# A change to a kernel

A Trainium2 kernel in raw Bass. Each change is traced through the code before it is run; then its result is given, and at the end why.

## The inputs

From the reference program:

~~~python
D_MODEL = 1024
BATCH = 1
SEQ = 128
DEPTH = 2
DEC_BATCH = 1
DEC_SEQ = 256
PAST_LEN = 128
GRID_W = 64
Q_BLOCK = 128
EPS = 1e-6
ROPE_THETA = 10000.0
N_EVEN = (DEPTH + 1) // 2
N_ODD = DEPTH // 2
N_MOD = 6
HY_DIM = D_MODEL // 2
HY_ORDER = 2
FILT_EMB = 33
FILT_BANDS = (FILT_EMB - 1) // 2
FILT_HIDDEN = 64
HY_MIN_DECAY = math.log(1e-2) / 1.5
HY_MAX_DECAY = math.log(1e-2) / 0.3
GQA_HEADS = 8
GQA_KV_HEADS = 2
GQA_HEAD_DIM = 64
GQA_Q = GQA_HEADS * GQA_HEAD_DIM
GQA_KV = GQA_KV_HEADS * GQA_HEAD_DIM
EVEN_IN = (HY_ORDER + 1) * HY_DIM + GQA_Q + 2 * GQA_KV
EVEN_OUT = HY_DIM + GQA_Q
MLA_HEADS = 16
MLA_NOPE_DIM = 64
MLA_ROPE_DIM = 32
MLA_QK_DIM = MLA_NOPE_DIM + MLA_ROPE_DIM
MLA_V_DIM = 64
MLA_Q_RANK = 256
MLA_KV_RANK = 128
ODD_IN = MLA_Q_RANK + MLA_KV_RANK + MLA_ROPE_DIM
ODD_OUT = MLA_HEADS * MLA_V_DIM
N_EXPERTS = 16
N_GROUPS = 4
EXPERTS_PER_GROUP = N_EXPERTS // N_GROUPS
TOP_K = 2
D_EXPERT = 256
~~~

The reference program's inputs, by name, type and shape:

~~~text
x_prompt: float32 [1, 128, 1024]
x_sample: float32 [1, 256, 1024]
cache_gqa_k: float32 [1, 1, 128, 2, 64]
cache_gqa_v: float32 [1, 1, 128, 2, 64]
cache_mla_ckv: float32 [1, 1, 128, 128]
cache_mla_krope: float32 [1, 1, 128, 32]
c: float32 [1, 1024]
c_ctx: float32 [1024]
norm_mix: float32 [2, 1024]
norm_ffn: float32 [2, 1024]
w_mod: float32 [2, 1024, 6144]
b_mod: float32 [2, 6144]
ev_w_in: float32 [1, 1024, 2304]
ev_conv_w: float32 [1, 3, 1536]
ev_conv_b: float32 [1, 1536]
ev_filt_w1: float32 [1, 33, 64]
ev_filt_b1: float32 [1, 64]
ev_filt_w2: float32 [1, 64, 64]
ev_filt_b2: float32 [1, 64]
ev_filt_w3: float32 [1, 64, 2048]
ev_filt_b3: float32 [1, 2048]
ev_filt_freq: float32 [1, 64]
ev_hy_bias: float32 [1, 2, 512]
ev_q_norm: float32 [1, 64]
ev_k_norm: float32 [1, 64]
ev_w_out: float32 [1, 1024, 1024]
od_w_in: float32 [1, 1024, 416]
od_q_lora_norm: float32 [1, 256]
od_kv_lora_norm: float32 [1, 128]
od_w_uq: float32 [1, 256, 1536]
od_w_ukv: float32 [1, 128, 2048]
od_q_norm: float32 [1, 96]
od_k_norm: float32 [1, 96]
od_w_out: float32 [1, 1024, 1024]
router_w: float32 [1024, 16]
router_bias: float32 [16]
moe_w_gate: float32 [2, 16, 1024, 256]
moe_w_up: float32 [2, 16, 1024, 256]
moe_w_down: float32 [2, 16, 256, 1024]
~~~

## The kernel

This version passes the check below. Parts that the changes do not touch are left out, as marked.

~~~python
import math
from contextlib import ExitStack
import numpy as np
import concourse.bass as bass
from concourse import mybir
F32 = mybir.dt.float32
ALU = mybir.AluOpType
ACT = mybir.ActivationFunctionType
AXX = mybir.AxisListType.X
P = 128
D = 1024
KT = D // P
NPR, NSA, PAST = 128, 256, 128
T = NPR + NSA
NT = T // P
GRP = [0, 1, 1]
EPS = 1e-6
HY = D // 2
NCH = HY // P
HID, EMB = 64, 33
QH, KVH, HD = 8, 2, 64
MH, NOPE, ROPE, VD = 16, 64, 32, 64
QK = NOPE + ROPE
QR, KVR = 256, 128
ODD_IN = QR + KVR + ROPE
HG = 4
NE, DE, NG, EPG = 16, 256, 4, 4
GRID_W = 64
RING = 9
PIECE = 2048
HALF = 64
NPAIR = NE // 2
NOVER = 11
NMAIN = NE * HALF
NROWS = NMAIN + NOVER * HALF
EARLY = [(0, 0), (0, 1), (1, 0), (1, 1), (0, 2)]
OVER_SLOT = (0, 1, 4)
TWO_PI_A = 6.28125
TWO_PI_B = float(np.float32(np.round((2 * math.pi - TWO_PI_A) * 2**20) / 2**20))
TWO_PI_C = float(2 * math.pi - TWO_PI_A - TWO_PI_B)
ROUNDER = 1.5 * 2.0**23
SIN_MAX = 3.1415925
SH1, SC1, G1, SH2, SC2, G2 = range(6)
def halves(*vectors):
    return [(l, v, half) for l, v in vectors for half in range(2)]
CHUNKS = {
# ... lines 47 to 52 left out
MODA_ORDER = [(0, 0), (0, 1), (1, 0), (1, 1)]
MLA_NORM_STEPS = 12
MLA_NORM_AT = {1: (0,), 2: (1,), 3: (2,), 4: (3,), 7: (4,), 8: (8,), 9: (9,), 10: (10,), 11: (11,)}
GQA_AHEAD, MLA_AHEAD = 4, 3
GQA_AT = {3 + 3 * (i - GQA_AHEAD): i for i in range(GQA_AHEAD, len(CHUNKS["gqa"]) + 1)}
MLA_AT = {(i - MLA_AHEAD, 3): i for i in range(MLA_AHEAD, len(CHUNKS["mla"]) + 1)}
XT_BANKS, GU_BANKS, MT_BANKS, Y_BANKS = (0, 1), (2, 3), (4, 5), (6, 7)
def shape_constants():
# ... lines 61 to 63 left out
    c["slots"] = np.tile(np.arange(P), (P, 1))
# ... lines 65 to 75 left out
    def odd_dft(n):
        j = np.arange(n)[:, None]
        f = np.arange(n)[None, :]
        a = np.pi * ((2 * f + 1) * j % (4 * n)) / (2 * n)
        return np.cos(a), np.sin(a)
# ... lines 81 to 96 left out
    def rope(width):
        half, npair = width // 2, width // 4
        fr = 10000.0 ** (-np.arange(npair) / npair)
        t = np.arange(NSA)
        co, si = [], []
        for pos in (t // GRID_W, t % GRID_W):
            a = pos[:, None] * fr[None, :]
            co += [np.cos(a), np.cos(a)]
            si += [-np.sin(a), np.sin(a)]
        both = np.stack([np.concatenate(co, 1), np.concatenate(si, 1)], 1)
        return both.reshape(2, P, 2, width).transpose(1, 0, 2, 3).reshape(P, 4 * width)
# ... lines 108 to 111 left out
    def __init__(self):
        self.uses = [0] * 8
        self.turn = 0
        self.jobs = {}
    def stage(self, name, count, banks=None):
        out = []
        for i in range(count):
            if banks is None:
                b = self.turn
                self.turn = (self.turn + 1) % 8
            else:
                b = banks[i % len(banks)]
            out.append((b, self.uses[b]))
            self.uses[b] += 1
        self.jobs[name] = out
    def __getitem__(self, key):
        return self.jobs[key[0]][key[1]]
def build_step(nc, d, o):
# ... lines 130 to 132 left out
    NHG = MH // HG
    B = Banks()
    BANK_S, BANK_PT, BANK_O, BANK_M = [0, 1], [2, 3], [4, 5], [6, 7]
    def mod_stage(where, i, banks=None):
        chunks = CHUNKS[where]
        if i < len(chunks):
            l, v, half = chunks[i]
            B.stage(f"mod{l}.{v}.{half}", 1, banks and [banks[i % 2]])
        if 1 <= i <= len(chunks):
            l, v, half = chunks[i - 1]
            turn = banks and [banks[(i - 1) % 2], banks[i % 2]]
            B.stage(f"modsel{l}.{v}.{half}", 2 if v in (G1, G2) else 1, turn)
    def moe_stage(l):
        B.stage(f"hT{l}.1", 6)
        B.stage(f"routerT{l}", 1)
        B.stage(f"router{l}", 1)
        B.stage(f"htok{l}", 6)
        for i in range(len(CHUNKS[f"ffn{l}"]) + 1):
            mod_stage(f"ffn{l}", i)
        B.stage(f"rank{l}", 1)
        B.stage(f"idx{l}", 1)
        B.jobs[f"moe{l}"] = list(B.uses)
# ... lines 155 to 214 left out
    def piece(name, src, *shape):
        at[name] = len(pieces)
        pieces.append([(src, 0, shape)])
    def mod_pieces(where):
        for l, v, half in CHUNKS[where]:
            c0 = v * D + half * 512
            for kh in range(2):
                w = d["w_mod"][l].rearrange("(p j) n -> p j n", j=KT)
                piece(f"mod{l}.{v}.{half}.{kh}", w[:, 4 * kh:4 * kh + 4, c0:c0 + 512], 4, 512)
    def out_pieces(l, w):
        w = w.rearrange("(j p) n -> p j n", p=P)
        for half in range(2):
            for kh in range(2):
                piece(f"out{l}.{half}.{kh}", w[:, 4 * kh:4 * kh + 4, half * 512:half * 512 + 512], 4, 512)
# ... lines 229 to 232 left out
        def part(e, kind):
            if kind == 2:
                return [(d["moe_w_down"][l, e].rearrange("(j p) n -> p j n", p=P), 0, (2, D))]
            k = slice(4 * kind, 4 * kind + 4)
            return [(gate[e, :, k, :], 0, (4, DE)), (up[e, :, k, :], 4 * DE, (4, DE))]
# ... lines 238 to 261 left out
    with ExitStack() as ctx:
        def sb(name, *shape):
            return ctx.enter_context(nc.sbuf_tensor(name, list(shape), F32))
        def sem(name):
            return ctx.enter_context(nc.semaphore(name))
# ... lines 267 to 287 left out
        pool_mark = sb("pool_mark", 1, 2)
        meta = ctx.enter_context(nc.sbuf_tensor("meta", [1, 2, 2 + NOVER], mybir.dt.int32))
        rows_in = ctx.enter_context(nc.sbuf_tensor("rows_in", [P, NPAIR], mybir.dt.int32))
        rows_over = ctx.enter_context(nc.sbuf_tensor("rows_over", [P, NOVER + 1], mybir.dt.int32))
        row_now = ctx.enter_context(nc.sbuf_tensor("row_now", [P, 1], mybir.dt.int32))
        rows_out = ctx.enter_context(nc.sbuf_tensor("rows_out", [P, 2 * NT], mybir.dt.int32))
# ... lines 294 to 305 left out
        h_rows = [nc.dram_tensor(f"h_rows{l}", [T, D], F32, kind="Internal").ap() for l in range(2)]
        y_rows = nc.dram_tensor("y_rows", [NROWS, D], F32, kind="Internal").ap()
        def view(off, *shape, parts=P):
            n = int(np.prod(shape))
            v = arena[0:parts, off:off + n]
            if len(shape) == 2:
                return v.rearrange("p (a b) -> p a b", b=shape[1])
            if len(shape) == 3:
                return v.rearrange("p (a b c) -> p a b c", b=shape[1], c=shape[2])
            if len(shape) == 4:
                return v.rearrange("p (a b c e) -> p a b c e", b=shape[1], c=shape[2], e=shape[3])
            return v
# ... lines 318 to 322 left out
        before, onesr, slots = view(4864, P), view(4992, P), view(19968, P)
# ... lines 324 to 329 left out
        H = view(0, 2, 2, NT, HY)
# ... lines 331 to 347 left out
        Y = view(13312, NT, 2, HY)
# ... lines 349 to 374 left out
        k4s = [view(4544, NT + 1, HG, QK), in_heads(flat_hT[:, NT * HG * QK:(2 * NT + 1) * HG * QK])]
        v4 = view(6080, NT + 1, HG, VD)
        q4T = view(7104, NT, HG, P, parts=QK)
        k4T = view(8640, HG, NT + 1, P, parts=QK)
        mprobs = view(10688, 2, T)
        mprobsT = view(11456, 2, 3, P)
        msq = view(12224, NT + 1, HG, QK)
        mrb = view(13760, 2, HG, ROPE)
        mtok = xn
        junk = view(12300, NT, QR + KVR)
        htok = xn
        y_of = [xn, hT[:, :, :].rearrange("p a b -> p (a b)").rearrange("p (a b) -> p a b", b=D)]
        xg = [y_of[1][:, t, :] for t in range(NT)] + [htok[:, t, :] for t in range(NT)] + [y_of[1][:, t, :] for t in range(2)]
        xg_over = y_of[1][:, 2, :]
        other_row = {"start": hT[:, :, :].rearrange("p a b -> p (a b)")[:, 0:512], "gqa": view(6144, 512),
                     "ffn0": view(19456, 512), "mla": view(19508, 512), "ffn1": view(19456, 512)}
        def modrow_of(where, i):
            return modrow[:, :] if i % 2 == 0 else other_row[where]
        ps = [ctx.enter_context(nc.psum_tensor(f"ps{b}", [P, 512], F32)) for b in range(8)]
        filled = [sem(f"filled{b}") for b in range(8)]
        drained = [sem(f"drained{b}") for b in range(8)]
        piece_full = [sem(f"piece_full{s}") for s in range(RING)]
        piece_used = sem("piece_used")
        in_cond, in_x, in_mod, in_filt, in_filt3, in_dft, in_conv, in_attn, in_mla, in_mla_w = (
            sem(n) for n in ("in_cond", "in_x", "in_mod", "in_filt", "in_filt3", "in_dft", "in_conv", "in_attn", "in_mla", "in_mla_w"))
        cond_zero, cond_ready = sem("cond_zero"), sem("cond_ready")
        ones_set = sem("ones_set")
        modrow_used = sem("modrow_used")
        moda_ready = sem("moda_ready")
        squares = sem("squares")
        meansq = sem("meansq")
        rootsq = sem("rootsq")
        xn_ready = sem("xn_ready")
        sin_arg, sin_done = sem("sin_arg"), sem("sin_done")
        esq_ready, eroot, escale_ready = sem("esq_ready"), sem("eroot"), sem("escale_ready")
        sum_ready, esq_used = sem("sum_ready"), sem("esq_used")
        spec_done = sem("spec_done")
        conv_copied, conv_done = sem("conv_copied"), sem("conv_done")
        y_ready = sem("y_ready")
        qsq_ready, qvar, qroot, qk_ready = sem("qsq_ready"), sem("qvar"), sem("qroot"), sem("qk_ready")
        negmax_ready = sem("negmax_ready")
        inv_root, qk_turned = sem("inv_root"), sem("qk_turned")
        pv_done = sem("pv_done")
        x_mixed = sem("x_mixed")
        x_done = sem("x_done")
        score_ready = sem("score_ready")
        gates_ready = sem("gates_ready")
        in_route = sem("in_route")
        per_layer = lambda name: [sem(f"{name}{l}") for l in range(2)]
        plan_sums, plan_ready, hit_ready, rows_ready = per_layer("plan_sums"), per_layer("plan_ready"), per_layer("hit_ready"), per_layer("rows_ready")
        h_stored, rows_zeroed = sem("h_stored"), sem("rows_zeroed")
        gathered = [sem(f"gathered{c}") for c in range(NPAIR)]
        early_full = [sem(f"early_full{i}") for i in range(len(EARLY))]
        over_done, over_stored = per_layer("over_done"), per_layer("over_stored")
        over_gathered, row_ready = per_layer("over_gathered"), per_layer("row_ready")
        over_full = [per_layer(f"over_full{k}") for k in "ABC"]
        over_free = [per_layer(f"over_free{k}") for k in "AB"]
        xt_full = [per_layer("xt_full_a"), per_layer("xt_full_d")]
        xt_read = [per_layer("xt_read_a"), per_layer("xt_read_d")]
        gu_full, silu_ready, mid_ready = per_layer("gu_full"), per_layer("silu_ready"), per_layer("mid_ready")
        mt_full, mt_read = per_layer("mt_full"), per_layer("mt_read")
        y_full = per_layer("y_full")
        y_read = [per_layer("y_read_a"), per_layer("y_read_d")]
        y_stored = [per_layer("y_stored_even"), per_layer("y_stored_odd")]
        y_back = [sem(f"y_back{t}") for t in range(NT)]
        lora_sq, lora_var, lora_root, lora_ready = sem("lora_sq"), sem("lora_var"), sem("lora_root"), sem("lora_ready")
        stored = sem("stored")
        def blocks_of(eng, l):
            eng.wait_ge(plan_ready[l], 1)
            return eng.value_load(meta[0:1, l, 0:1], min_val=1, max_val=NOVER)
        def ring_view(i, shape, off=0):
            s = (i % RING) * PIECE + off
            n = shape[0] * shape[1]
            return ring[:, s:s + n].rearrange("p (a b) -> p a b", b=shape[1])
        def filled_wait(eng, stage, i=0):
            b, n = B[stage, i]
            eng.wait_ge(filled[b], n + 1)
            return ps[b]
        def drained_wait(eng, stage, i=0):
            b, n = B[stage, i]
            eng.wait_ge(drained[b], n + 1)
        def drain_inc(ins, stage, i=0):
            ins.then_inc(drained[B[stage, i][0]], 1)
        def rope(eng, v, tbl, ra, rb, heads, width):
            c = width // 4
            split = lambda a: a.rearrange("p h (x y z) -> p h x y z", x=2, y=2)
            cos = tbl[:, 0, :].unsqueeze(1).broadcast_to([P, heads, width])
            sin = tbl[:, 1, :].rearrange("p (x y z) -> p x y z", x=2, y=2)
            eng.tensor_tensor(ra, v, cos, ALU.mult)
            for part in range(2):
                s = sin[:, :, part, :].unsqueeze(1).broadcast_to([P, heads, 2, c])
                eng.tensor_tensor(split(rb)[:, :, :, part, :], split(v)[:, :, :, 1 - part, :], s, ALU.mult)
            eng.drain()
            return eng.tensor_tensor(v, ra, rb, ALU.add)
        def mla_turn(eng, g, step, scr):
            nq, nkk = NT * HG, (NT + 1) * HG
            flat = lambda a: a.rearrange("p t h e -> p (t h) e")
            which, part = divmod(step - 4, 4)
            v, a, m = ((q4s[g % 2], 0, nq), (k4s[g % 2], nq, nkk))[which]
            if part == 0:
                return eng.tensor_tensor(flat(v), flat(v), statA[:, 1, a:a + m].unsqueeze(2).broadcast_to([P, m, QK]), ALU.mult)
            if part == 1:
                return eng.tensor_tensor(flat(v), flat(v), mgain[:, which, :].unsqueeze(1).broadcast_to([P, m, QK]), ALU.mult)
            t = part - 1
            return rope(eng, v[:, t, :, NOPE:QK], ropem[:, t - 1, :, :], scr[0], scr[1], HG, ROPE)
        consts_loaded = {}
        def load(eng, s, dst, src):
            eng.dma_start(dst, src).then_inc(s, 16)
            consts_loaded[s.name] = consts_loaded.get(s.name, 0) + 16
        LOADS = {"in_cond": 2, "in_x": 2, "in_mod": 11, "in_filt": 6, "in_filt3": 5, "in_mla_w": 3, "in_dft": 2, "in_conv": 2, "in_attn": 6, "in_mla": 7}
        def loaded(eng, s):
            eng.wait_ge(s, 16 * LOADS[s.name])
        block = ctx.enter_context(nc.Block())
        @block.sync
        def _(sp):
            def send(i, entry):
                if i >= RING:
                    sp.wait_ge(piece_used, i - RING + 1)
                for src, off, shape in entry:
                    sp.dma_start(ring_view(i, shape, off), src).then_inc(piece_full[i % RING], 16)
            def send_early(l):
                if l == 0:
                    for c in range(NCH):
                        drained_wait(sp, "inv1", c)
                else:
                    for t in range(NT):
                        drained_wait(sp, f"mO{NHG - 1}", t)
                for k, entry in enumerate(early[l]):
                    for src, off, shape in entry:
                        n = shape[0] * shape[1]
                        dst = early_w[:, k, off:off + n].rearrange("p (a b) -> p a b", b=shape[1])
                        sp.dma_start(dst, src).then_inc(early_full[k], 16)
            def send_over(l):
                nb = blocks_of(sp, l)
                with sp.Fori(0, nb) as b:
                    expert = sp.value_load(meta[0:1, l, bass.ds(b + 1, 1)], min_val=0, max_val=NE - 1)
                    for kh in range(2):
                        sp.wait_ge(over_free[kh][l], b + 1)
                        for w, which in enumerate(("moe_w_gate", "moe_w_up")):
                            src = d[which][l][bass.ds(expert, 1), :, :].rearrange("e (p j) n -> p (e j) n", j=KT)[:, 4 * kh:4 * kh + 4, :]
                            dst = early_w[:, OVER_SLOT[kh], 4 * DE * w:4 * DE * (w + 1)].rearrange("p (j n) -> p j n", n=DE)
                            sp.dma_start(dst, src).then_inc(over_full[kh][l], 16)
                    sp.wait_ge(over_done[l], b + 1)
                    src = d["moe_w_down"][l][bass.ds(expert, 1), :, :].rearrange("e (j p) n -> p (e j) n", p=P)
                    sp.dma_start(early_w[:, OVER_SLOT[2], :].rearrange("p (j n) -> p j n", n=D), src).then_inc(over_full[2][l], 16)
            for i, entry in enumerate(pieces):
                for l in range(2):
                    if i == at[f"moe{l}"]:
                        send_early(l)
                if i == at["after0"]:
                    send_over(0)
                if i == at["after0"] + 8:
                    sp.wait_ge(x_done, NT)
                    for j in range(2):
                        load(sp, in_mla_w, w_q[:, j, :], d["od_w_uq"][0, j * P:(j + 1) * P, :])
                    load(sp, in_mla_w, w_kv, d["od_w_ukv"][0])
                if i == 0:
                    load(sp, in_filt3, w3[0:HID, :, :], d["ev_filt_w3"][0].rearrange("k (a b) -> k a b", b=HY))
                    load(sp, in_filt3, w3[HID:HID + 1, :, :], d["ev_filt_b3"].rearrange("k (a b) -> k a b", b=HY))
                if i == 1:
                    loaded(sp, in_filt)
                    loaded(sp, in_mod)
                if i == 2:
                    load(sp, in_filt3, decay, d["decay"].rearrange("p (a b) -> p a b", b=HY))
                    load(sp, in_filt3, hybias[:, 0, :], d["ev_hy_bias"][0, 0].partition_broadcast(P))
                    load(sp, in_filt3, hybias[:, 1, :], d["ev_hy_bias"][0, 1].partition_broadcast(P))
                if i == 4:
                    load(sp, in_x, x[:, 0, :], d["x_prompt"][0])
                    load(sp, in_x, x[:, 1:NT, :], d["x_sample"][0].rearrange("(t p) n -> p t n", p=P))
                send(i, entry)
            send_over(1)
        @block.gpsimd
        def _(pool):
            pool.memset(pool_mark[:, :], 0.0)
            pool.memset(condT[:, :, :], 0.0).then_inc(cond_zero, 1)
            load(pool, in_dft, dftp, d["dft_p"].rearrange("p (a b) -> p a b", b=NPR))
            load(pool, in_dft, dfts, d["dft_s"].rearrange("p (a b c) -> p a b c", b=2, c=NSA))
            load(pool, in_attn, ropeq[:, :, :, :], d["rope_q"].rearrange("p (a b c) -> p a b c", b=2, c=HD))
            load(pool, in_attn, qkgain[:, 0, :], d["ev_q_norm"][0].partition_broadcast(P))
            load(pool, in_attn, qkgain[:, 1, :], d["ev_k_norm"][0].partition_broadcast(P))
            load(pool, in_attn, ck[:, :], d["cache_gqa_k"][0, 0].rearrange("t h e -> t (h e)"))
            load(pool, in_attn, cv[:, :], d["cache_gqa_v"][0, 0].rearrange("t h e -> t (h e)"))
            load(pool, in_attn, routb[:, :], d["router_bias"].partition_broadcast(P))
            pool.wait_ge(qk_ready, 1)
            pool.dma_start(y_rows[NMAIN:NROWS, :], d["zero_row"].partition_broadcast(NROWS - NMAIN)).then_inc(rows_zeroed, 16)
            pool.dma_start(st_k[0, 0].rearrange("t h e -> t (h e)"), qkv[:, 0, QH * HD:QH * HD + KVH * HD]).then_inc(stored, 16)
            pool.dma_start(st_v[0, 0].rearrange("t h e -> t (h e)"), qkv[:, 0, QH * HD + KVH * HD:]).then_inc(stored, 16)
            for l in range(2):
                for i in range(6):
                    drained_wait(pool, f"hT{l}.1", i)
                load(pool, in_route, before, d["before"])
                load(pool, in_route, slots, d["slots"])
                load(pool, in_route, ids[:, :], d["ids"])
                for i in range(6):
                    drained_wait(pool, f"htok{l}", i)
                pool.dma_start(h_rows[l].rearrange("(t p) n -> p t n", p=P), htok[:, :, :]).then_inc(h_stored, 16)
                pool.wait_ge(rows_zeroed, 16)
                pool.dma_start(y_rows[NROWS - 1:NROWS, :], d["zero_row"]).then_inc(over_stored[l], 16)
                pool.wait_ge(h_stored, 16 * (l + 1))
                pool.wait_ge(rows_ready[l], 1)
                for c in range(NPAIR):
                    if c >= 2 * NT:
                        pool.wait_ge(xt_full[1][l], c - 2 * NT + 1)
                    pool.indirect_dma_start(xg[c], None, h_rows[l], bass.IndirectOffsetOnAxis(ap=rows_in[:, c:c + 1], axis=0)).then_inc(
                        gathered[c], 16)
                drained_wait(pool, f"idx{l}")
                pool.wait_ge(xt_full[1][l], 3)
                pool.indirect_dma_start(xg_over, None, h_rows[l], bass.IndirectOffsetOnAxis(ap=rows_over[:, 0:1], axis=0)).then_inc(
                    over_gathered[l], 16)
                nb = blocks_of(pool, l)
                with pool.Fori(0, nb) as b:
                    pool.wait_ge(row_ready[l], b + 1)
                    pool.wait_ge(xt_full[1][l], b + (NPAIR + 1))
                    pool.tensor_tensor(pool_mark[:, :], pool_mark[:, :], pool_mark[:, :], ALU.mult)
                    pool.drain()
                    pool.indirect_dma_start(xg_over, None, h_rows[l], bass.IndirectOffsetOnAxis(ap=row_now[:, :], axis=0)).then_inc(
                        over_gathered[l], 16)
                    pool.wait_ge(over_done[l], b + 2)
                    pool.wait_ge(y_read[1][l], b + (NE + 1))
                    pool.dma_start(y_rows[bass.ds(b * HALF + NMAIN, HALF), :], ysb[0:HALF, 0, :]).then_inc(over_stored[l], 16)
                pool.wait_ge(over_stored[l], nb * 16 + 16)
                pool.tensor_tensor(pool_mark[:, :], pool_mark[:, :], pool_mark[:, :], ALU.mult)
                pool.drain()
                for c in range(2):
                    pool.wait_ge(y_stored[c][l], 16 * (NPAIR // 2))
                for t in range(NT):
                    for s in range(2):
                        pool.indirect_dma_start(y_of[s][:, t, :], None, y_rows, bass.IndirectOffsetOnAxis(ap=rows_out[:, 2 * t + s:2 * t + s + 1], axis=0)).then_inc(
                            y_back[t], 16)
                pool.wait_ge(x_done, NT * (l + 1))
                if l == 1:
                    break
                load(pool, in_mla, ckv_c, d["cache_mla_ckv"][0, 0])
                load(pool, in_mla, kr_c, d["cache_mla_krope"][0, 0])
                load(pool, in_mla, lgain[:, 0:QR], d["od_q_lora_norm"][0].partition_broadcast(P))
                load(pool, in_mla, lgain[:, QR:QR + KVR], d["od_kv_lora_norm"][0].partition_broadcast(P))
                load(pool, in_mla, mgain[:, 0, :], d["od_q_norm"][0].partition_broadcast(P))
                load(pool, in_mla, mgain[:, 1, :], d["od_k_norm"][0].partition_broadcast(P))
                load(pool, in_mla, ropem, d["rope_m"].rearrange("p (a b c) -> p a b c", b=2, c=ROPE))
                pool.wait_ge(lora_ready, 1)
                pool.dma_start(st_ckv[0, 0], um[:, 0, QR:QR + KVR]).then_inc(stored, 16)
                pool.dma_start(st_kr[0, 0], um[:, 0, QR + KVR:]).then_inc(stored, 16)
                for g in range(NHG):
                    pool.wait_ge(inv_root, g + 1)
                    for step in range(4, 8):
                        mla_turn(pool, g, step, (msq[:, 0, :, 0:ROPE], msq[:, 1, :, 0:ROPE]))
                        if step == 7:
                            pool.drain().then_inc(qk_turned, 1)
                        else:
                            pool.drain()
            pool.dma_start(y_prompt[0], x[:, 0, :]).then_inc(stored, 16)
            pool.dma_start(y_sample[0].rearrange("(t p) n -> p t n", p=P), x[:, 1:NT, :]).then_inc(stored, 16)
            pool.wait_ge(stored, 16 * 6)
        @block.tensor
        def _(pe):
            def claim(stage, i=0):
                b, n = B[stage, i]
                if n:
                    pe.wait_ge(drained[b], n)
                return ps[b]
            def fill_inc(ins, stage, i=0):
                ins.then_inc(filled[B[stage, i][0]], 1)
            def weights(name, shape):
                i = at[name]
                pe.wait_ge(piece_full[i % RING], goal[i])
                return ring_view(i, shape)
            due = [0, piece_used]
            def piece_end(count=1):
                due[0] += count
            def product(out, lhsT, rhs, **kw):
                mm = pe.matmul(out, lhsT, rhs, **kw)
                if due[0]:
                    mm.then_inc(due[1], due[0])
                    due[:] = [0, piece_used]
                return mm
            def turn(out, src):
                mm = pe.transpose(out, src, ident[:, :])
                if due[0]:
                    mm.then_inc(due[1], due[0])
                    due[:] = [0, piece_used]
                return mm
            def mod_step(where, i):
                chunks = CHUNKS[where]
                if i < len(chunks):
                    l, v, half = chunks[i]
                    name = f"mod{l}.{v}.{half}"
                    bank = claim(name)
                    if where == "start" and i == 0:
                        pe.wait_ge(ones_set, 1)
                        loaded(pe, in_mod)
                        pe.wait_ge(cond_ready, 2)
                    for kh in range(2):
                        w = weights(f"{name}.{kh}", (4, 512))
                        for g in range(4):
                            mm = product(bank[32 * g:32 * g + 32, :], condT[:, 4 * kh + g, :], w[:, g, :],
                                         start=kh == 0, stop=kh == 1 and g > 0)
                        if kh == 0:
                            mm.then_inc(piece_used, 1)
                    mm.then_inc(piece_used, 1)
                    n = 512 if v in (G1, G2) else 2
                    bias = (chunksel[:, l * 12 + 2 * v + half, :], bmod[:, :]) if n > 2 else (zero2[:, :], zero2[:, :])
                    fill_inc(product(bank[0:2, 0:n], *bias, start=False, stop=True), name)
                if 1 <= i <= len(chunks):
                    l, v, half = chunks[i - 1]
                    row = modrow_of(where, i - 1)
                    drained_wait(pe, f"mod{l}.{v}.{half}")
                    sel = f"modsel{l}.{v}.{half}"
                    if v in (G1, G2):
                        for c in range(2):
                            bank = claim(sel, c)
                            for n0 in (0, 256):
                                mm = product(bank[:, n0:n0 + 256], rowsel[:, c, :], row[:, n0:n0 + 256], start=True, stop=True)
                            fill_inc(mm, sel, c)
                    else:
                        bank = claim(sel)
                        for j in range(KT):
                            mm = product(bank[64 * half:64 * half + 64, 2 * j:2 * j + 2], row[:, j::KT], rowsel[:, :, 0], start=True, stop=True)
                        fill_inc(mm, sel)
            def norm_transposes(l, which):
                stage = f"hT{l}.{which}"
                for t in range(NT):
                    pe.wait_ge(xn_ready, (2 * l + which) * NT + t + 1)
                    for q in range(2):
                        bank = claim(stage, 2 * t + q)
                        for j in range(4):
                            mm = turn(bank[:, j * P:(j + 1) * P], xn[:, t, 4 * q + j::KT])
                        fill_inc(mm, stage, 2 * t + q)
            def out_projection(l):
                for half in range(2):
                    for i in range(NT):
                        claim(f"out{l}", half * NT + i)
                    for kh in range(2):
                        w = weights(f"out{l}.{half}.{kh}", (4, 512))
                        for t in range(NT):
                            bank = ps[B[f"out{l}", half * NT + t][0]]
                            for k in range(4):
                                mm = product(bank[:, :], hT[:, 4 * kh + k, t * P:(t + 1) * P], w[:, k, :],
                                               start=kh == 0 and k == 0, stop=kh == 1 and k == 3)
                            if kh == 1:
                                fill_inc(mm, f"out{l}", half * NT + t)
                        if kh == 0:
                            mm.then_inc(piece_used, 1)
                    piece_end()
            def attention(tag, units, heads_n, lhs_q, rhs_k, v_of):
                n = len(units)
                pT = probsT if tag == "g" else mprobsT
                pr = probs if tag == "g" else mprobs
                S, PT, O = f"{tag}S", f"{tag}PT", f"{tag}O"
                if tag != "g":
                    S, PT, O = f"mS{tag}", f"mPT{tag}", f"mO{tag}"
                for i in range(n + 3):
                    if 2 <= i <= n + 1:
                        j = i - 2
                        t, h = units[j]
                        bank = claim(PT, j)
                        drained_wait(pe, S, j)
                        for kt in range(1 if t == 0 else NT):
                            mm = turn(bank[:, kt * P:(kt + 1) * P], pr[:, j % 2, kt * P:(kt + 1) * P])
                        fill_inc(mm, PT, j)
                    if i < n:
                        t, h = units[i]
                        nk = P if t == 0 else T
                        bank = claim(S, i)
                        mm = product(bank[:, 0:nk], lhs_q(t, h), rhs_k(t, h), start=True, stop=True)
                        fill_inc(mm, S, i)
                    if i >= 3:
                        j = i - 3
                        t, h = units[j]
                        drained_wait(pe, PT, j)
                        if h == 0:
                            claim(O, t)
                        bank = ps[B[O, t][0]]
                        vs = v_of(t, h)
                        for kt, v in enumerate(vs):
                            mm = product(bank[:, h * HD:(h + 1) * HD], pT[:, j % 2, kt, :], v,
                                           start=kt == 0, stop=kt == len(vs) - 1)
                        if h == heads_n - 1:
                            fill_inc(mm, O, t)
                        else:
                            mm.then_inc(pv_done, 1)
                    if tag == "g" and i in GQA_AT:
                        mod_step("gqa", GQA_AT[i])
                    if tag != "g" and (int(tag), i) in MLA_AT:
                        mod_step("mla", MLA_AT[int(tag), i])
            def experts(l):
                nb = blocks_of(pe, l)
                for b, n in enumerate(B.jobs[f"moe{l}"]):
                    if n:
                        pe.wait_ge(drained[b], n)
                def turn_in(src, n):
                    for half in range(2):
                        if n is not None:
                            pe.wait_ge(xt_read[half][l], n)
                        for q in range(4):
                            mm = pe.transpose(ps[XT_BANKS[half]][:, q * P:(q + 1) * P], src[:, (4 * half + q) * P:(4 * half + q + 1) * P], ident[:, :])
                        mm.then_inc(xt_full[half][l], 1)
                def gate_up(kh, bank, xT, w):
                    for q in range(4):
                        k = 4 * kh + q
                        for f in range(2):
                            mm = product(bank[HALF * f:HALF * f + HALF, 0:2 * P].rearrange("p (a b) -> p a b", a=2), xT[:, k, :], w[:, :, q, P * f:P * f + P],
                                         start=k == 0, stop=k == KT - 1)
                    return mm
                def turn_mid(e, n):
                    pe.wait_ge(mid_ready[l], n)
                    mm = pe.transpose(ps[MT_BANKS[e % 2]][:, 0:P], mid[:, e % 2, :], ident[:, :])
                    mm.then_inc(mt_full[l], 1)
                def down(e, w, first_inc=None):
                    for ft in range(2):
                        for half in range(2):
                            mm = product(ps[Y_BANKS[e % 2]][HALF * half:HALF * half + HALF, :], midT[:, e % 2, HALF * ft:HALF * ft + HALF],
                                         w[:, ft, 512 * half:512 * half + 512], start=ft == 0, stop=ft == 1)
                            if ft == 0 and half == 1 and first_inc is not None:
                                mm.then_inc(first_inc, 1)
                    return mm
                def four(a):
                    return a.rearrange("p (w k n) -> p w k n", w=2, n=DE)
                def main_turn(c):
                    if c < NPAIR:
                        pe.wait_ge(gathered[c], 16 * (l + 1))
                        turn_in(xg[c], c if c else None)
                    else:
                        pe.wait_ge(over_gathered[l], 16)
                        turn_in(xg_over, c)
                def expert_weights(e, kind, shape):
                    if (e, kind) in EARLY:
                        k = EARLY.index((e, kind))
                        pe.wait_ge(early_full[k], (l + 1) * 16 * len(early[l][k]))
                        return early_w[:, k, :].rearrange("p (a b) -> p a b", b=shape[1])
                    return weights(f"w{l}.{e}.{kind}", shape)
# ... lines 805 to 818 left out
                def main_mid(e):
                    if e >= 2:
                        pe.wait_ge(mt_read[l], e - 1)
                    turn_mid(e, e + 1)
                def main_down(e):
                    pe.wait_ge(mt_read[l], e + 1)
                    if e >= 2:
                        for half in range(2):
                            pe.wait_ge(y_read[half][l], e - 1)
                    first_free = {1: over_free[0][l], 2: over_free[1][l], 3: over_done[l]}
                    w = expert_weights(e, 2, (2, D))
                    mm = down(e, w, first_free.get(e))
                    mm.then_inc(y_full[l], 1)
                    piece_end(int((e, 2) not in EARLY))
# ... lines 833 to 1051 left out
            def gqa_v(t, h):
                c0 = (QH + KVH) * HD + (h // 4) * HD
                own = [qkv[:, s, c0:c0 + HD] for s in range(NT)]
                cached = cv[:, (h // 4) * HD:(h // 4 + 1) * HD]
                return [own[0]] if t == 0 else [cached, own[1], own[2]]
# ... lines 1057 to 1096 left out
            def project(g):
                for t in range(NT):
                    bank = claim(f"mq{g}", t)
                    for k in range(2):
                        mm = product(bank[:, 0:HG * QK], cT[:, k, t * P:(t + 1) * P],
                                       w_q[:, k, g * HG * QK:(g + 1) * HG * QK], start=k == 0, stop=k == 1)
                    fill_inc(mm, f"mq{g}", t)
                project_kv(g, "mk", 0)
            def project_kv(g, stage, e0):
                w = w_kv[:, g * 512:(g + 1) * 512].rearrange("p (h e) -> p h e", h=HG)
                for t in range(NT + 1):
                    bank = claim(f"{stage}{g}", t)
                    lhs = cvT if t == NT else cT[:, 2, t * P:(t + 1) * P]
                    mm = product(bank[:, 0:HG * NOPE].rearrange("p (h e) -> p h e", h=HG), lhs, w[:, :, e0:e0 + NOPE], start=True, stop=True)
                    fill_inc(mm, f"{stage}{g}", t)
# ... lines 1112 to 1154 left out
        def _(act):
# ... lines 1156 to 1179 left out
            def copy_out(stage, i, dst, src, **kw):
                filled_wait(act, stage, i)
                drain_inc(act.activation(dst, src, kw.pop("func", ACT.Copy), **kw), stage, i)
            def bank_of(stage, i=0):
                return ps[B[stage, i][0]]
            def mod_step(where, i):
                chunks = CHUNKS[where]
                if i < len(chunks):
                    l, v, half = chunks[i]
                    copy_out(f"mod{l}.{v}.{half}", 0, modrow_of(where, i), bank_of(f"mod{l}.{v}.{half}")[:, :])
                if 1 <= i <= len(chunks) and chunks[i - 1][1] in (G1, G2):
                    l, v, half = chunks[i - 1]
                    for c in range(2):
                        sel = f"modsel{l}.{v}.{half}"
                        copy_out(sel, c, gb[:, c, half * 512:half * 512 + 512], bank_of(sel, c)[:, :])
            def norm(l, which, x_sem, x_count):
                s = 2 * l + which
                for t in range(NT):
                    act.wait_ge(x_sem, x_count - (NT - 1 - t) if which else x_count)
                    act.activation(xn[:, t, :], x[:, t, :], ACT.Square, accum_out=ssq[:, s, t:t + 1]).then_inc(squares, 1)
                    act.wait_ge(meansq, s * NT + t + 1)
                    act.activation(ssq[:, s, t:t + 1], ssq[:, s, t:t + 1], ACT.Sqrt).then_inc(rootsq, 1)
            def modulate(l, which):
                act.wait_ge(moda_ready, MODA_ORDER.index((l, which)) + 1)
                sh = 0 if which == 0 else 3
                for i in range(0, 6, 2):
                    t, q = i // 2, i % 2
                    bank = filled_wait(act, f"hT{l}.{which}", i)
                    for j in range(4):
                        k = 4 * q + j
                        ins = act.activation(hT[:, k, t * P:(t + 1) * P], bank[:, j * P:(j + 1) * P], ACT.Identity,
                                             bias=modT[:, l, sh, k, GRP[t]:GRP[t] + 1],
                                             scale=modA[:, l, which, k, GRP[t]:GRP[t] + 1])
                    drain_inc(ins, f"hT{l}.{which}", i)
            def mla_root(g):
                act.wait_ge(qvar, 2 + g)
                act.activation(statA[:, 1, 0:28], statA[:, 0, 0:28], ACT.Sqrt).then_inc(qroot, 1)
            def attention(tag, units):
                S, PT = (f"{tag}S", f"{tag}PT") if tag == "g" else (f"mS{tag}", f"mPT{tag}")
# ... lines 1219 to 1237 left out
                def rows_copy(dst, rows):
                    act.activation(dst, ps[XT_BANKS[0]][:, :].rearrange("p (a b) -> p a b", b=P)[:, :, 0:rows], ACT.Copy).then_inc(xt_read[0][l], 1)
                def silu(e):
                    act.activation(sil[:, e % 2, :], ps[GU_BANKS[e % 2]][:, 0:P], ACT.Silu).then_inc(silu_ready[l], 1)
                def turned(e):
                    act.activation(midT[:, e % 2, :], ps[MT_BANKS[e % 2]][:, 0:P], ACT.Copy).then_inc(mt_read[l], 1)
                def result(dst, e, done):
                    act.activation(dst, ps[Y_BANKS[e % 2]][0:HALF, :], ACT.Copy).then_inc(done[l], 1)
                def store(c):
                    for half in range(2):
                        act.wait_ge(y_read[half][l], 2 * c + 2)
                    act.dma_start(y_rows[P * c:P * c + P, :], ysb[:, c % 2, :]).then_inc(y_stored[c % 2][l], 16)
                def main_turned(e):
                    act.wait_ge(mt_full[l], e + 1)
                    if e >= 2:
                        act.wait_ge(y_full[l], e - 1)
                    turned(e)
                def main_result(e):
                    c, row = e // 2, HALF * (e % 2)
                    act.wait_ge(y_full[l], e + 1)
                    if c >= 2:
                        act.wait_ge(y_stored[c % 2][l], 16 * (c // 2))
                    result(ysb[row:row + HALF, c % 2, 0:512], e, y_read[0])
# ... lines 1261 to 1293 left out
            def moe(l):
                norm(l, 1, x_mixed, 2 * NT * (l + 1))
                modulate(l, 1)
                copy_out(f"routerT{l}", 0, modrow[0:NE, 0:T], bank_of(f"routerT{l}")[0:NE, 0:T], func=ACT.Sigmoid)
                for i in range(6):
                    t, q = i // 2, i % 2
                    copy_out(f"htok{l}", i, htok[:, t, q * 512:q * 512 + 512], bank_of(f"htok{l}", i)[:, :])
                for i in range(3):
                    mod_step(f"ffn{l}", i)
                experts(l)
# ... lines 1304 to 1307 left out
            for od in range(2):
                for t in range(NT):
# ... lines 1310 to 1321 left out
                    act.activation(sqs[:, n % 2, 1, :], filt[:, t, 1, :], ACT.Square)
                    act.drain().then_inc(esq_ready, 1)
                if od == 1:
                    modulate(0, 0)
# ... lines 1326 to 1359 left out
            for t in range(NT):
                copy_out("um", t, um[:, t, :], bank_of("um", t)[:, 0:ODD_IN])
            act.drain()
            for t in range(NT):
                act.activation(junk[:, t, 0:QR], um[:, t, 0:QR], ACT.Square, accum_out=statA[:, 0, t:t + 1])
# ... lines 1365 to 1373 left out
            def queries_keys(g):
                for t in range(NT):
                    copy_out(f"mq{g}", t, q4s[g % 2][:, t, :, :].rearrange("p h e -> p (h e)"), bank_of(f"mq{g}", t)[:, 0:HG * QK])
                for t in range(NT + 1):
                    copy_out(f"mk{g}", t, k4s[g % 2][:, t, :, 0:NOPE],
                             bank_of(f"mk{g}", t)[:, 0:HG * NOPE].rearrange("p (h e) -> p h e", h=HG))
# ... lines 1380 to 1399 left out
        def _(dve):
            def settle():
                dve.drain()
            def bank_of(stage, i=0):
                return ps[B[stage, i][0]]
            def mod_step(where, i):
# ... lines 1406 to 1417 left out
                A = modA[:, l, which, :, :]
# ... lines 1419 to 1422 left out
            def norm_tile(s, t):
                dve.wait_ge(squares, s * NT + t + 1)
                r = ssq[:, s, t:t + 1]
                dve.tensor_scalar(r, r, 1.0 / D, EPS, ALU.mult, ALU.add).then_inc(meansq, 1)
                dve.wait_ge(rootsq, s * NT + t + 1)
                dve.reciprocal(r, r)
                settle()
                dve.tensor_scalar(xn[:, t, :], x[:, t, :], r, None, ALU.mult).then_inc(xn_ready, 1)
            def norm(s):
                for t in range(NT):
                    norm_tile(s, t)
            def modulate(l, which):
                settle()
                sh = 0 if which == 0 else 3
                for i in range(1, 6, 2):
                    t, q = i // 2, i % 2
                    bank = filled_wait(dve, f"hT{l}.{which}", i)
                    for j in range(4):
                        k = 4 * q + j
                        ins = dve.tensor_scalar(hT[:, k, t * P:(t + 1) * P], bank[:, j * P:(j + 1) * P],
                                                modA[:, l, which, k, GRP[t]:GRP[t] + 1],
                                                modT[:, l, sh, k, GRP[t]:GRP[t] + 1], ALU.mult, ALU.add)
                    drain_inc(ins, f"hT{l}.{which}", i)
            def attention(tag, units, heads, o_dst):
                S, PT, O = (f"{tag}S", f"{tag}PT", f"{tag}O") if tag == "g" else (f"mS{tag}", f"mPT{tag}", f"mO{tag}")
# ... lines 1448 to 1483 left out
            def mla_norm(g, step):
# ... lines 1485 to 1509 left out
                if step >= 8:
                    mla_turn(dve, g, step, (mrb[:, 0, :, :], mrb[:, 1, :, :]))
                    if step == 11:
                        dve.drain().then_inc(qk_ready, 1)
            def out_projection(l):
                for half in range(2):
# ... lines 1516 to 1549 left out
                def first_best(out, v, n, rank, best):
                    dve.tensor_reduce(best, by(v, n), AXX, ALU.max)
                    settle()
                    dve.tensor_tensor(by(out, n), by(v, n), wide(best, NT, n), ALU.is_equal)
                    settle()
                    dve.tensor_tensor(by(out, n), by(out, n), every(rank, n), ALU.mult)
                    settle()
                    dve.tensor_reduce(best, by(out, n), AXX, ALU.max)
                    settle()
                    dve.tensor_tensor(by(out, n), by(out, n), wide(best, NT, n), ALU.is_equal)
                    settle()
# ... lines 1561 to 1582 left out
            def make_plan(l):
# ... lines 1584 to 1652 left out
                for i in range(2 * NT):
# ... lines 1654 to 1657 left out
                    ins = dve.tensor_scalar(plan[:, 304 + 16 * i:304 + 16 * i + NOVER], slots[:, 0:NOVER], block_o[:, i:i + 1], ids[:, t:t + 1], ALU.is_equal, ALU.mult)
                dve.drain().then_inc(hit_ready[l], 1)
                bank = filled_wait(dve, f"idx{l}")
                dve.tensor_copy(rows_in[:, :], bank[:, 0:NPAIR]).then_inc(rows_ready[l], 1)
# ... lines 1662 to 1667 left out
                def rows_copy(dst, rows):
                    dve.tensor_copy(dst, ps[XT_BANKS[1]][:, :].rearrange("p (a b) -> p a b", b=P)[:, :, 0:rows]).then_inc(xt_read[1][l], 1)
                def middle(e):
                    dve.tensor_tensor(mid[:, e % 2, :], sil[:, e % 2, :], ps[GU_BANKS[e % 2]][:, P:2 * P], ALU.mult).then_inc(mid_ready[l], 1)
                def result(dst, e):
                    dve.tensor_copy(dst, ps[Y_BANKS[e % 2]][HALF:P, :]).then_inc(y_read[1][l], 1)
                def main_result(e):
                    c, row = e // 2, HALF * (e % 2)
                    dve.wait_ge(y_full[l], e + 1)
                    if c >= 2:
                        dve.wait_ge(y_stored[c % 2][l], 16 * (c // 2))
                    result(ysb[row:row + HALF, c % 2, 512:], e)
# ... lines 1680 to 1718 left out
            def moe(l):
                modulate(l, 1)
                route(l)
                make_plan(l)
                experts(l)
            dve.memset(hidden[HID:HID + 1, :], 1.0)
            dve.memset(zero2[:, :], 0.0)
            dve.memset(onesm, 1.0)
            dve.drain().then_inc(ones_set, 1)
            for e in range(NE):
                dve.memset(rank_e[:, e:e + 1], float(NE - e))
# ... lines 1730 to 1748 left out
            for od in range(2):
# ... lines 1750 to 1765 left out
                for g in range(2):
                    bank = filled_wait(dve, f"energy{od}", g)
                    drain_inc(dve.tensor_scalar(esc[:, g, :], bank[:, :], 0.5, EPS, ALU.mult, ALU.add), f"energy{od}", g)
                    dve.drain().then_inc(eroot, 1)
                for g in range(2):
                    dve.wait_ge(escale_ready, 2 * od + g + 1)
# ... lines 1772 to 1782 left out
                for ft in range(NT):
                    dve.tensor_tensor(H[:, od, 0, ft, :], H[:, od, 0, ft, :], hybias[:, od, :], ALU.add)
                dve.drain().then_inc(spec_done, 6)
                if od == 0:
                    loaded(dve, in_mod)
# ... lines 1788 to 1790 left out
                    drain_inc(ins, "convT")
                    dve.drain().then_inc(conv_copied, 1)
            loaded(dve, in_attn)
            dve.tensor_scalar(qkgain[:, 0, :], qkgain[:, 0, :], HD ** -0.5, None, ALU.mult)
            QKH = QH + KVH
# ... lines 1796 to 1876 left out
_OUTS = [(1, NPR, D), (1, NSA, D), (1, 1, NPR, KVH, HD), (1, 1, NPR, KVH, HD), (1, 1, NPR, KVR), (1, 1, NPR, ROPE)]
def kernel(**inputs):
# ... lines 1879 to 1882 left out
    for name, a in list(inputs.items()) + list(shape_constants().items()):
        a = np.ascontiguousarray(a)
        arrays[f"in_{name}_dram"] = a
        dram[name] = nc.dram_tensor(f"in_{name}_dram", a.shape, mybir.dt.from_np(a.dtype), kind="ExternalInput").ap()
    outs = [nc.dram_tensor(f"out_{i}_dram", shape, F32, kind="ExternalOutput").ap() for i, shape in enumerate(_OUTS)]
# ... lines 1888 to 1891 left out
~~~

## The check

Each version is built for the chip and then run in the instruction-level simulator with its race detector on. The run must end, and the outputs must be finite and agree with the reference within bounds. A version can fail by a data race, a semaphore race, a deadlock, NaN or inf, wrong values, a read of memory that it has not written, or a refusal by the build. The simulator fills memory that was never written with NaN and refuses most reads of bytes that still belong to an earlier tile. The race detector takes semaphore waits and drains, with what follows from them, as order. Queue order serves between TensorE's matmuls and transposes, except in the row-tile case below; on another engine it does not order a compute instruction's write after an earlier compute instruction's read, whatever the distance. It also counts as data races, when nothing orders them, two engines on one PSUM bank and 32-partition quadrant, reads included; two matmuls from different row tiles of one tiling mode into one bank and quadrant; and two Pool instructions in which different Q7 cores both read or both write the same 16 partitions, the cores being counted from each operand's start partition. A wait on an engine's compute instruction covers its earlier compute instructions. Most reads of SBUF or PSUM bytes last written under another tensor's name are refused, padding included.

## Change 1, to the kernel above

~~~diff
--- before.py
+++ after.py
@@ -572,6 +572,7 @@
                 pool.dma_start(y_rows[NROWS - 1:NROWS, :], d["zero_row"]).then_inc(over_stored[l], 16)
                 pool.wait_ge(h_stored, 16 * (l + 1))
                 pool.wait_ge(rows_ready[l], 1)
+                pool.drain()
                 for c in range(NPAIR):
                     if c >= 2 * NT:
                         pool.wait_ge(xt_full[1][l], c - 2 * NT + 1)
@@ -586,9 +587,9 @@
                     pool.wait_ge(row_ready[l], b + 1)
                     pool.wait_ge(xt_full[1][l], b + (NPAIR + 1))
                     pool.tensor_tensor(pool_mark[:, :], pool_mark[:, :], pool_mark[:, :], ALU.mult)
-                    pool.drain()
                     pool.indirect_dma_start(xg_over, None, h_rows[l], bass.IndirectOffsetOnAxis(ap=row_now[:, :], axis=0)).then_inc(
                         over_gathered[l], 16)
+                    pool.drain()
                     pool.wait_ge(over_done[l], b + 2)
                     pool.wait_ge(y_read[1][l], b + (NE + 1))
                     pool.dma_start(y_rows[bass.ds(b * HALF + NMAIN, HALF), :], ysb[0:HALF, 0, :]).then_inc(over_stored[l], 16)
~~~

### Trace

1. The diff, in order.
   - Hunk 1 adds `pool.drain()` on the Pool queue, once per layer, after `pool.wait_ge(rows_ready[l], 1)` and before the eight gathers into `xg[c]`. It names no buffer and no semaphore.
   - Hunk 2, inside `pool.Fori(0, nb)`, takes the drain from between the `pool_mark` multiply and the indirect gather into `xg_over`, and puts it after that gather, before `pool.wait_ge(over_done[l], b + 2)`. Shapes, indices and semaphore counts stay.

2. Hunk 1: could the drain wait for something that Pool itself must still release? At l=0 the earlier Pool engine work is the two memsets at the top; the rest are DMAs and waits. At l=1 it also includes the `mla_turn` steps, each already followed by a drain. The DMAs issued before it (`before`, `slots`, `ids`, `h_rows`, `zero_row` and the earlier ones) depend on no later Pool instruction, so even a drain that covered them would end. The cores go idle and the queue goes on.

3. Which instructions touch `pool_mark`? They are the memset, the loop's multiply and the multiply after the loop. The multiply reads and writes `[1, 2]` on partition 0, which core 0 serves.
   - l=0, b=0: memset, then hunk 1's drain, then multiply. Ordered by the drain.
   - b=0 to b=1: multiply, gather, moved drain, two waits, store, next trip's waits, multiply. A drain lies between.
   - b=nb-1 to the tail: the moved drain lies between the last loop multiply and the tail multiply.
   - tail at l=0 to l=1, b=0: the tail's own drain, then hunk 1's drain.
   With nb=1 and nb=11 the sequence is the same, and min_val=1 gives at least one trip. Every pair on these bytes stays separated.

4. Does the gather share bytes with the multiply now directly in front of it? It reads `row_now[:, :]` and `h_rows[l]` and writes `xg_over`, which is `y_of[1][:, 2, :]`, a view of `hT`. The multiply touches only `pool_mark`, a separate tensor. No pair arises between the two neighbours.

5. Is the gather still ordered after the writer of `row_now`? `pool.wait_ge(row_ready[l], b + 1)` precedes it on the Pool queue, both before and after the change: at b=0 it needs 1, at b=5 it needs 6, at b=10 it needs 11. The drain waited for Pool's own engine and never for the producer, so the order comes from the wait. The lines that raise `row_ready` are left out, and the diff leaves them alone.

6. Is overwriting `xg_over` ordered after TensorE's earlier reads? `turn_in` ends each half with `mm.then_inc(xt_full[half][l], 1)`. Half 1 comes last, so a wait on it also covers half 0's transposes. At b=0 the wait is for 9: eight turns for c=0..7, plus the `xg_over` turn at c=8. At b=1 it is 10, at b=10 it is 19. These waits still stand ahead of the gather.

7. Could a wait with a loop-dependent count need an engine instruction and a drain before a DMA can rely on it? The same loop has `pool.wait_ge(y_read[1][l], b + (NE + 1))` followed at once by the store of `ysb[0:HALF, 0, :]`, with neither between. The gathers with c >= 6 show the indirect form directly after `xt_full` waits. The Trainium skill's DMA page says that any semaphore wait for a DMA happens on the issuing sequencer before dispatch. That supports the order without the drain, though the builder's placing of register-valued waits is not printed.

8. `over_gathered[l]`: can two gathers fill one count? The first adds 16. TensorE's c=8 turn waits for 16 before raising `xt_full[1]` to 9, and the b=0 gather waits for 9. So its increments follow that wait. The moved drain leaves this chain whole; later waits are in left-out lines.

9. Could the moved drain hang the loop? It follows the gather, whose waits have passed; the gather needs only `h_rows` and `row_now`. If the drain covered descriptor generation or even the transfer, neither needs `over_done` or `y_read`. TensorE gets its data, and `over_done` can reach b+2. Nothing closes a cycle.

10. The store of `ysb` and the tail gathers into `y_of` keep `over_done`, `y_read`, `over_stored` and `y_stored`. The riskiest access is the gather's write to `xg_over` with its read of `row_now`, closed by `pool.wait_ge(xt_full[1][l], b + (NPAIR + 1))` and the `row_ready` wait. The remaining doubt is how register-valued waits bind to an indirect DMA. The forecast is a pass.

Verdict before the run: it passes the check (chance of passing: 83 in 100).

### Result

The version passed the check. It also gave the right result on a Trainium2 chip.

## Why change 1 passed

A near version failed with a data race:

~~~text
RaceCondition: Single-core race (core 0)
READ(pool_mark) without proper synchronization with prior op WRITE(pool_mark) which is Pool instruction #33, but this READ is only synchronized with Pool instructions through #6.
Prior Instruction I-631 :  PL TensorTensor wait:S[xt_full_d0]>=R[Pool_tmp_628] out=[dt.float32@pool_mark_set:[[2, 1], [1, 2]]] in=[dt.float32@pool_mark_set:[[2, 1], [1, 2]], dt.float32@pool_mark_set:[[2, 1], [1, 2]]] op=AluOpType.mult 
Current Instruction I-631 :  PL TensorTensor wait:S[xt_full_d0]>=R[Pool_tmp_628] out=[dt.float32@pool_mark_set:[[2, 1], [1, 2]]] in=[dt.float32@pool_mark_set:[[2, 1], [1, 2]], dt.float32@pool_mark_set:[[2, 1], [1, 2]]] op=AluOpType.mult 
~~~

From that version to this one:

~~~diff
--- before.py
+++ after.py
@@ -573,4 +573,5 @@
                 pool.wait_ge(h_stored, 16 * (l + 1))
                 pool.wait_ge(rows_ready[l], 1)
+                pool.drain()
                 for c in range(NPAIR):
                     if c >= 2 * NT:
@@ -589,4 +590,5 @@
                     pool.indirect_dma_start(xg_over, None, h_rows[l], bass.IndirectOffsetOnAxis(ap=row_now[:, :], axis=0)).then_inc(
                         over_gathered[l], 16)
+                    pool.drain()
                     pool.wait_ge(over_done[l], b + 2)
                     pool.wait_ge(y_read[1][l], b + (NE + 1))
~~~

The change could most easily have broken the order of the loop's multiply against itself. `pool.tensor_tensor(pool_mark[:, :], pool_mark[:, :], pool_mark[:, :], ALU.mult)` reads and writes the same two elements in every trip and carries no `then_inc`. The waits in the loop follow the progress of other parts; none waits for an increment by that multiply. The deciding rule, from the check's text and the message, is that order comes from semaphore waits and drains.

The near version has no drain in the loop. Its message names the pair: I-631 reads `pool_mark` against the earlier write by I-631, Pool instruction #33, while order reaches only #6. Prior and current are one instruction in two trips, and `xt_full_d0` places it in layer 0.

The drain now standing after the indirect gather lies between the multiply of trip b and that of trip b+1, and between the last trip and the multiply after the loop. Its place before or after the gather does not matter for these bytes, since the gather touches `xg_over`, `row_now` and `h_rows[l]`.

The drain ahead of the `xg[c]` gathers runs once per layer, before the loop, so it cannot separate two trips.

The trace in hindsight. The forecast was right, and step 3 decided it: it follows b=0 to b=1 and the last trip to the tail multiply, and names the moved drain as what separates them. That is the pair in the near version's message.

Step 10 calls the gather's write to `xg_over` the riskiest access, while the near version failed on `pool_mark`. The counts hold: 8 + 1 = 9 at b=0 and 19 at b=10 for `xt_full`, and 11 for `row_ready`.

Steps 6 and 8 rest partly on the left-out calls of `main_turn`, step 5 on the unseen raising of `row_ready`, and step 9 on most of the increments of `over_done`. The doubt in steps 7 and 10, whether a register-valued wait holds for a following indirect gather without a drain between, is settled for this build by the simulator pass, and the chip run gave the right result.

To carry over. When a drain moves inside a hardware loop, follow each buffer that the loop's own engine both reads and writes across the back edge, from trip b to trip b+1 and from the last trip to the code after it, and check that a drain, or a semaphore wait that covers the earlier access, still lies on each path.
